# A change to a kernel

A Trainium2 kernel in raw Bass. Each change is traced through the code before it is run; then its result is given, and at the end why.

## The inputs

From the reference program:

~~~python
D_MODEL = 1024
BATCH = 1
SEQ = 1024
DEPTH = 1
DEC_BATCH = 8
DEC_SEQ = 8
PAST_LEN = 4096
PAGE_SIZE = 128
MLA_HEADS = 8
NOPE_DIM = 64
ROPE_DIM = 32
V_DIM = 64
Q_LORA = 384
KV_LORA = 256
MLA_WIDTH = MLA_HEADS * V_DIM
MLA_SCALE = (NOPE_DIM + ROPE_DIM) ** -0.5
ROPE_THETA = 10000.0
Q_BLOCK = 128
CONV_DIM = D_MODEL // 2
CONV_WIDTH = 3
MEM_LEN = 256
X_HEADS = 4
X_HEAD_DIM = 128
X_WIDTH = X_HEADS * X_HEAD_DIM
X_SCALE = X_HEAD_DIM ** -0.5
N_BRANCH = 3
NORM_EPS = 1e-6
DEEPNORM_ALPHA = (2 * DEPTH) ** 0.25
DEEPNORM_BETA = (8 * DEPTH) ** -0.25
NEG_INF = -1e30
SPLIT_SIZES = (Q_LORA, KV_LORA, ROPE_DIM, MLA_WIDTH,
               CONV_DIM, CONV_DIM, CONV_DIM, CONV_DIM,
               X_WIDTH, X_WIDTH, N_BRANCH * D_MODEL)
IN_COLS = int(sum(SPLIT_SIZES))
SPLIT_POINTS = tuple(int(v) for v in np.cumsum(SPLIT_SIZES)[:-1])
kernel_name = "hybrid_mla_shortconv_memxattn_step"
~~~

The reference program's inputs, by name, type and shape:

~~~text
x_prompt: float32 [1, 1024, 1024]
x_sample: float32 [8, 8, 1024]
mem_prompt: float32 [1, 256, 1024]
cache_ckv: float32 [1, 320, 128, 256]
cache_kr: float32 [1, 320, 128, 32]
cache_conv: float32 [1, 8, 2, 512]
cache_mem_k: float32 [1, 8, 256, 4, 128]
cache_mem_v: float32 [1, 8, 256, 4, 128]
page_table: int32 [8, 32]
w_in: float32 [1, 1024, 7328]
q_norm_g: float32 [1, 384]
kv_norm_g: float32 [1, 256]
w_uq: float32 [1, 384, 768]
w_uk: float32 [1, 256, 8, 64]
w_uv: float32 [1, 256, 8, 64]
conv_w: float32 [1, 3, 512]
w_mk: float32 [1, 1024, 512]
w_mv: float32 [1, 1024, 512]
w_p_mla: float32 [1, 512, 1024]
w_p_conv: float32 [1, 512, 1024]
w_p_x: float32 [1, 512, 1024]
w_o: float32 [1, 1024, 1024]
ln_g: float32 [1, 1024]
ln_b: float32 [1, 1024]
~~~

## The kernel

This version passes the check below. Parts that the changes do not touch are left out, as marked.

~~~python
from contextlib import ExitStack
import numpy as np
import concourse.bass as bass
from concourse import mybir
F32 = mybir.dt.float32
F32R = mybir.dt.float32r
I32 = mybir.dt.int32
ALU = mybir.AluOpType
ACT = mybir.ActivationFunctionType
AX = mybir.AxisListType.X
P = 128
BANK = 512
# ... lines 13 to 15 left out
SEQ, DECB, DECS, MEM = 1024, 8, 8, 256
CONV_W = 3
NS = DECB * DECS
T = SEQ + NS
# ... lines 20 to 55 left out
class Map:
    def __init__(self, nc, at):
        self.nc, self.at = nc, at
    def __call__(self, name, shape, dt=F32):
        n = 4
        for s in shape[1:]:
            n *= s
        t = self.nc.alloc_sbuf_tensor_at(name, shape, dt, offset=self.at)
# ... lines 64 to 112 left out
        sem = lambda n: k["sem"]("p1_" + n)
# ... lines 114 to 421 left out
        sem = lambda n: k["sem"]("p2_" + n)
# ... lines 423 to 611 left out
def prompt_attention(nc, ps, a, k, at):
# ... lines 613 to 617 left out
    PR, PT, LAG = 8, 4, 3
# ... lines 619 to 640 left out
    ring = []
    for g in range(NB + LAG):
        ring += chunks(g - LAG)[:2] + turns(g) + chunks(g - LAG)[2:]
    place = {r: p for p, r in enumerate(ring)}
    chunk_no = {r: c for c, r in enumerate([r for r in ring if r[0] == "chunk"])}
    turn_no = {r: c for c, r in enumerate([r for r in ring if r[0] == "turn"])}
# ... lines 647 to 652 left out
    with ExitStack() as c:
        sem = lambda n: k["sem"]("p3_" + n)
# ... lines 655 to 660 left out
        def wait_out(eng, item):
            if item[0] == "turn":
                eng.wait_ge(lo_done, turn_no[item] + 1)
            else:
                eng.wait_ge((pt_act, pt_dve)[chunk_no[item] % 2], chunk_no[item] // 2 + 1)
# ... lines 666 to 680 left out
        def _(pe):
            def turn(item):
                _, n, part = item
                p = place[item]
                if p >= 2:
                    wait_out(pe, ring[p - 2])
# ... lines 687 to 691 left out
            def turn_probs(item):
                _, g, m = item
                p = place[item]
                wait_out(pe, ring[p - 2])
# ... lines 696 to 790 left out
                if g < NB:
                    exp(2 * g)
                for item in turns(g):
                    high(item)
                for item in mine[1:]:
                    keep(item)
                if g > LAG:
                    keep_low(g - LAG - 1)
        @block.vector
        def _(dve):
            def lower(item):
                dve.wait_ge(hi_done, turn_no[item] + 1)
                src, hi, lo = turn_ends(item)
                dve.tensor_tensor(lo, src, f32(hi), ALU.subtract).then_inc(lo_done, 1)
            def keep(item):
                c = chunk_no[item]
                dve.wait_ge(turned, place[item] + 1)
                if c >= PT:
                    dve.wait_ge(valued, c - PT + 1)
                src, dst = chunk_ends(item)
                dve.tensor_copy(dst, src).then_inc(pt_dve, 1)
            def row_max(n):
                w, b = (units[n][1] + 1) * P, 2 * (n % 2)
                dve.wait_ge(scored, n + 1)
                if n >= PR:
                    dve.wait_ge(exped, n - PR + 1)
                src = ps[:, b:b + n_chunks(n), :].rearrange("p b w -> p (b w)")
                dve.tensor_reduce(nmax[:, n % PR:n % PR + 1], src[:, 0:w], AX, ALU.max, negate=True).then_inc(maxed, 1)
            def recip(n):
                dve.wait_ge(exped, n + 1)
                if n >= PR:
                    dve.wait_ge(normed, n - PR + 1)
                dve.reciprocal(rec[:, n % PR:n % PR + 1], tot[:, n % PR:n % PR + 1]).then_inc(recd, 1)
            def join(g):
                h, j = blocks[g]
                q0 = 0 if j else P
                out = k["y_mla"][(h % 2) * VD:(h % 2 + 1) * VD, h // 2, j * QB:(j + 1) * QB]
                dve.wait_ge(low_done, g + 1)
                if q0:
                    dve.tensor_copy(out[:, 0:q0], ps[0:VD, 6 + g % 2, 0:q0])
                dve.tensor_tensor(out[:, q0:QB], ps[0:VD, 6 + g % 2, q0:QB], low[:, g % 2, q0:QB],
                                  ALU.add).then_inc(y_done, 1)
            for g in range(NB + LAG + 1):
                mine = [item for item in chunks(g - LAG) if chunk_no[item] % 2 == 1]
                if 1 <= g <= NB:
                    recip(2 * g - 2)
                if g < NB:
                    row_max(2 * g)
                for item in mine[:1]:
                    keep(item)
                if 1 <= g <= NB:
                    recip(2 * g - 1)
                if g < NB:
                    row_max(2 * g + 1)
                for item in turns(g):
                    lower(item)
                for item in mine[1:]:
                    keep(item)
                if g > LAG:
                    join(g - LAG - 1)
        @block.gpsimd
        def _(pool):
            for n in range(NU):
                w = (units[n][1] + 1) * P
                pool.wait_ge(recd, n + 1)
                nc.gpsimd.tensor_scalar(pr[:, n % PR, 0:w], pr[:, n % PR, 0:w], rec[:, n % PR:n % PR + 1], None,
                                        ALU.mult).then_inc(normed, 1)
G = NPAGES // 4
NG = DECB * G
S, LAG, AHEAD, NAT, NSC, RAWR, IN_FLIGHT = 4, G, 6, G + 11, G + 4, 8, 4
def decode_space(nc, k, at):
    e = {}
    m = Map(nc, at)
    e["qlat"], e["qrope"] = m("p5_qlat", [P, CT, DECB, H * DECS]), m("p5_qrope", [P, DECB, H * DECS])
    e["mask"] = m("p5_mask", [H * DECS, DECB, NS])
    e["pages"], e["rows"] = m("p5_pages", [P, DECB * NPAGES], I32), m("p5_rows", [P, NG], I32)
    e["row_in"] = m("p5_row_in", [P, 1])
    e["raw_r"] = m("p5_rawr", [P, RAWR, 4 * ROPE])
    e["raw_r_end"] = m.at
    e["end"] = k["top"] + 4 * QT * H * QK - 16 * NAT * KVL
# ... lines 871 to 880 stand in the diff
    m = Map(nc, k["keys_at"])
    e["kT"], e["rT"] = m("p5_kT", [P, 2 * S, 4, KVL // 32, 32]), m("p5_rT", [P, 2 * S, 4, 32])
    return e
KEYS_EARLY = (7, 11, 15, 19, 23, 27, 32, 32)
# ... lines 885 to 899 stand in the diff
    s = n % NAT
    wait_pages(dve, e, n)
    return dve.transpose(e["kT"][:, key_slot(n)].rearrange("p a d w -> p (a d w)"),
                         e["raw_c"][:, s].rearrange("p a c -> p (a c)"))
def turn_rotary(dve, e, n):
    for x in (n, n + 1):
        wait_rotary(dve, e, x)
    s, x = n % RAWR, key_slot(n)
    return dve.transpose(e["rT"][:, x:x + 2].rearrange("p x a w -> p (x a w)"),
                         e["raw_r"][:, s:s + 2, :].rearrange("p x w -> p (x w)"))
def load_queries(sp, k, e, b):
    for i in range(4):
        sp.dma_start(e["q_rows"][32 * i:32 * (i + 1), b % 2, :, :], k["q_kept"][b]).then_inc(e["q_in"][b % 2], 16)
def gather_pages(nc, a, e, n):
    x = n - IN_FLIGHT
    if x >= 0:
        wait_pages(nc.gpsimd, e, x)
# ... lines 917 to 930 stand in the diff
    for j in range(4):
# ... lines 932 to 938 stand in the diff
                                 bass.IndirectOffsetOnAxis(e["rows"][:, n:n + 1], 0),
                                 bounds_check=32 * a["cache_ckv"].shape[1] - 1).then_inc(e["raw_r_in"][n % RAWR], 16)
def cross_prompt(nc, ps, a, k, at, e, clear_old):
    m = Map(nc, at)
    MT = MEM // P
    mem, memTh = k["mem"], m("p4_memTh", [P, KT, MEM], F32R)
    wuk, qlat, qrope = k["ukv"][:, 0], e["qlat"], e["qrope"]
    w = k["w_mk"], m("p4_w", [P, KT, XW])
    mkv = m("p4_mkv", [P, 2, MT, XW])
    kT = m("p4_kT", [P, XH, MEM])
    PR = 4
    pr, pt = m("p4_pr", [P, PR, MEM]), m("p4_pt", [P, 2, MT, BANK])
    wukT, qsT = m("p5_wukT", [NOPE, H, KVL]), m("p5_qsT", [NOPE, H, NS])
    nmax, tot, rec = m("p4_nmax", [P, PR]), m("p4_tot", [P, PR]), m("p4_rec", [P, PR])
    assert m.at <= k["dec_at"]
    m = Map(nc, e["end"])
    memTl = m("p4_memTl", [P, KT, MEM], F32R)
    wh, wl = m("p4_wh", [P, 2, KT, XW], F32R), m("p4_wl", [P, 2, KT, XW], F32R)
    assert m.at <= TOP - 4 * 2 * CT * H * VD
    KV_BANK, LAT_BANK, KT_BANK = ((7, 4), (5, 6)), (1, 2), (0, 3)
    units = [(4 * b + i, h) for b in range(NPT // 4) for h in range(XH) for i in range(4)]
    NU = len(units)
    k["y_x_rest"] = (*units[NU - 4], 5 + (NU // 4 - 1) % 2)
    with ExitStack() as c:
        sem = lambda n: k["sem"]("p4_" + n)
        w_got, out = sem("w_got"), k["stored"][1]
        got, pages_in, rows_done = sem("got"), sem("pages_in"), sem("rows_done")
        q_turned, q_kept, uk_turned, uk_kept = sem("q_turned"), sem("q_kept"), sem("uk_turned"), sem("uk_kept")
        lat_done, lat_kept = sem("lat_done"), sem("lat_kept")
        turned, kv_done, kv_kept = sem("turned"), sem("kv_done"), sem("kv_kept")
        mh_done, ml_done, wh_done, wk_low, wv_low = (sem("mh_done"), sem("ml_done"), sem("wh_done"), sem("wk_low"),
                                                     sem("wv_low"))
        k_turned, kt_done = sem("k_turned"), sem("kt_done")
        scored, maxed, exped, recd = sem("scored"), sem("maxed"), sem("exped"), sem("recd")
        normed, p_turned, pt_done = sem("normed"), sem("p_turned"), sem("pt_done")
        o_done, y_kept, q_stored = sem("o_done"), sem("y_kept"), sem("q_stored")
        block = c.enter_context(nc.Block())
        @block.sync
        def _(sp):
            sp.dma_start(e["pages"][:, :], a["page_table"].rearrange("(o b) n -> o (b n)", o=1)
                         .broadcast_to((P, DECB * NPAGES))).then_inc(pages_in, 16)
            sp.dma_start(e["row_in"][:, :], a["row_in"]).then_inc(pages_in, 16)
            sp.dma_start(w[1][:, :, :], a["w_mv"][0].rearrange("(t p) n -> p t n", p=P)).then_inc(w_got, 16)
            sp.dma_start(e["mask"][:, :, :], a["new_mask"]).then_inc(got, 16)
            sp.wait_ge(pages_in, 32)
            regs = [sp.alloc_register(f"early_page{j}") for j in range(4)]
            sp.wait_ge(lat_kept, 1)
            for t in range(CT):
                for z in range(4):
                    sp.dma_start(k["q_kept"][:, :, 4 * t + z, :].rearrange("b r w -> r b w"),
                                 qlat[32 * z:32 * (z + 1), t, :, :]).then_inc(q_stored, 16)
            for n in range(1, RAWR, 2):
                load_rotary(sp, a, e, regs, n)
            sp.wait_ge(q_stored, 16 * 4 * CT)
            for b in range(2):
                load_queries(sp, k, e, b)
            sp.wait_ge(kv_kept, 4)
            sp.dma_start(a["new_mem_k"][0, 0].rearrange("(t p) h d -> p t (h d)", p=P), mkv[:, 0]).then_inc(out, 16)
            sp.dma_start(a["new_mem_v"][0, 0].rearrange("(t p) h d -> p t (h d)", p=P), mkv[:, 1]).then_inc(out, 16)
            sp.wait_ge(got, 16)
            sp.wait_ge(out, 32)
        @block.tensor
        def _(pe):
            for t in range(KT):
                for j in range(MT):
                    last = pe.transpose(ps[:, t // 2, (t % 2) * MEM + j * P:(t % 2) * MEM + (j + 1) * P],
                                        mem[:, j, t * P:(t + 1) * P], k["ident"][:, :])
                if t % 2:
                    last.then_inc(turned, 1)
            def memory(kind, low, chunks):
                for t in chunks:
                    if t % 2 == 0:
                        pe.wait_ge(ml_done, 4 if kind else t // 2 + 1)
                    pe.wait_ge(low, t + 1)
                    for n, (x, w) in enumerate(((memTh, wh), (memTh, wl), (memTl, wh))):
                        for j in range(MT):
                            last = pe.matmul(ps[:, KV_BANK[kind][j], :], x[:, t, j * P:(j + 1) * P], w[:, kind, t, :],
                                             start=(t == 0 and n == 0), stop=(t == KT - 1 and n == 2))
                            if t == KT - 1 and n == 2:
                                last.then_inc(kv_done, 1)
# ... lines 1019 to 1128 left out
        def _(dve):
# ... lines 1130 to 1173 left out
            for n in range(NU + 1):
# ... lines 1175 to 1188 left out
                for x in [x for x, behind in enumerate(KEYS_EARLY) if behind == n]:
                    turn_key_group(dve, e, x)
                    if x % 2:
                        turn_rotary(dve, e, x - 1).then_inc(e["keys_done"], 1)
        @block.gpsimd
        def _(pool):
# ... lines 1195 to 1199 left out
            for n in range(0, RAWR, 2):
                gather_rotary(nc, a, e, n)
            pool.wait_ge(kv_done, 4)
            for n in range(NAT):
# ... lines 1204 to 1207 left out
X_PARTS = ((B11, T1, T2), (B21, T3), (B22, T4))
T_ORDER = (T1, T2, T3, T4)
X_BLOCK = 4 * KH * 2 * PW
def load_mem(sp, a, kv, b, done):
    for j, name in enumerate(("cache_mem_k", "cache_mem_v")):
        sp.dma_start(kv[:, j], a[name][0, b].rearrange("(t p) h d -> p t (h d)", p=P)).then_inc(done, 16)
def load_x(sp, k, late, blk, part):
    sp.dma_start(f32(late["x"][blk][part][:, :, :]), k["x_kept"][blk][part]).then_inc(late["x_in"][blk], 16)
def split_high(nc, act, e, n):
    blk = T_ORDER[n]
    hi, lo = e["x"][blk]
    act.wait_ge(e["x_in"][blk], e["x_all"][blk])
    nc.scalar.activation(hi[:, :, :], f32(lo[:, :, :]), ACT.Copy).then_inc(e["t_high"], 1)
def split_low(dve, e, n):
    hi, lo = e["x"][T_ORDER[n]]
    dve.wait_ge(e["t_high"], n + 1)
    dve.tensor_tensor(lo[:, :, :], f32(lo[:, :, :]), f32(hi[:, :, :]), ALU.subtract).then_inc(e["t_low"], 1)
def late_space(nc, k, e, at, dec_at):
    late = {}
    m = Map(nc, k["kv_at"])
    late["kv"] = m("p6_kv_early", [P, KV_EARLY, 2, MEM // P, XW])
    assert m.at <= k["dec_at"]
    m = Map(nc, at)
    late["q"] = m("p6_q", [P, DECB, XH, P // XH])
    assert m.at <= at + 4 * (2 * NT * ROPE + CT * NS + NS + KVL) == dec_at
    m = Map(nc, dec_at)
    late["kv_mid"] = m("p6_kv_mid", [P, KV_MID, 2, MEM // P, XW])
    late["kv_rest"] = m.at
    late["x_at"] = x_at = TOP - 14 * X_BLOCK
    late["x"] = [[Map(nc, x_at + X_AT[blk, part] * X_BLOCK)(f"p7_x{blk}_{part}", [P, KH, 2 * PW], F32R)
                  for part in range(2)] for blk in range(7)]
    x_in = [k["sem"](f"p7_x_in{z}") for z in range(3)]
    late["x_in"] = {blk: x_in[z] for z, part in enumerate(X_PARTS) for blk in part}
    late["x_all"] = {blk: 16 * sum(1 if b in T_ORDER else 2 for b in part) for part in X_PARTS for blk in part}
    late["t_high"], late["t_low"] = k["sem"]("p7_t_high"), k["sem"]("p7_t_low")
    def x_free(blk, part):
        lo = x_at + X_AT[blk, part] * X_BLOCK
        assert e["raw_r_end"] <= lo and lo + X_BLOCK <= e["end"] + 16 * NAT * KVL
        lo -= e["end"]
        slots = range(max(lo, 0) // (16 * KVL), (lo + X_BLOCK - 1) // (16 * KVL) + 1)
        return max(max(n for n in range(NG) if n % NAT == s) for s in slots) + 1
    late["x_free"] = x_free
    return late
def decode_attention(nc, ps, a, k, at, e, late, clear_old):
    R = H * DECS
    HK = BANK // 2
    NB = KVL // 32
    raw_c, raw_r, raw_in, raw_r_in = e["raw_c"], e["raw_r"], e["raw_in"], e["raw_r_in"]
    qlat, qrope, mask, wuv = e["qlat"], e["qrope"], e["mask"], k["ukv"][:, 1]
    q_rows, q_in = e["q_rows"], e["q_in"]
    kT, rT = e["kT"], e["rT"]
    m = Map(nc, at + 8 * S * P * (NB + 1))
    sc, zero = m("p5_sc", [P, NSC, HK]), m("p5_zero", [P, HK])
    sn = m("p5_sn", [R, 2, NS])
    pt = m("p5_pt", [P, 2, 2, 2, P])
    ptn = m("p5_ptn", [NS, 2, R])
    gmax, nmax, mh = m("p5_gmax", [P, 2, G + 2]), m("p5_nmax", [P, 2]), m("p5_mh", [P, 2])
    tots, tot, rec = m("p5_tots", [P, 2, G + 1]), m("p5_tot", [P, 2]), m("p5_rec", [P, 2])
    tlow, tsum = m("p5_tlow", [R, 2]), m("p5_tsum", [R, 2])
    on, pair_id = m("p5_on", [P, KVL]), m("p5_pair_id", [P, R])
    oT = m("p5_oT", [P, CT, H, NS])
    SIDE = 4
    def probs_at(p):
        return 5 + p // 2 % 2, pt[:, p // 2 % 2]
    def acc(b):
        return 0 if b == DECB - 1 else 7
    assert m.at <= k["kv_at"]
    with ExitStack() as c:
        sem = lambda n: k["sem"]("p5_" + n)
        keys_done, scored, s_done = e["keys_done"], sem("scored"), sem("s_done")
        side_turned, side_kept, cleared = sem("side_turned"), sem("side_kept"), sem("cleared")
        upper, shifted, low_max, maxed, exped = (sem("upper"), sem("shifted"), sem("low_max"), sem("maxed"),
                                                 sem("exped"))
        tot_done, tot_shift, tot_sum, rec_low, recd = (sem("tot_done"), sem("tot_shift"), sem("tot_sum"),
                                                       sem("rec_low"), sem("recd"))
        p_turned, pt_done, pv_done = sem("p_turned"), sem("pt_done"), sem("pv_done")
        o_normed, o_turned, o_placed = sem("o_normed"), sem("o_turned"), sem("o_placed")
        y_done, q6_clear = sem("y_done"), sem("q6_clear")
        block = c.enter_context(nc.Block())
        item = lambda b, g: b * (G + 1) + g
# ... lines 1288 to 1296 stand in the diff
                if n % G == 3 and b >= 2:
                    sp.wait_ge(scored, (b - 1) * G // S)
                    load_queries(sp, k, e, b)
                b, late_by = divmod(n - (NG - G - 3), 6)
                if 0 <= b < KV_EARLY and not late_by:
                    load_mem(sp, a, late["kv"][:, b], b, k["kv_early"][b])
            mid = list(range(KV_EARLY, KV_EARLY + KV_MID))
            for blk, part in X_EARLY:
                if mid and late["x_free"](blk, part) > NG - LAG:
                    sp.wait_ge(scored, NG // S)
                    for b in mid:
                        load_mem(sp, a, late["kv_mid"][:, b - KV_EARLY], b, k["kv_early"][b])
                    mid = []
                sp.wait_ge(pv_done, late["x_free"](blk, part))
                load_x(sp, k, late, blk, part)
        @block.tensor
        def _(pe):
            def turn_side(j):
                if j:
                    pe.wait_ge(side_kept, j)
                pe.wait_ge(exped, j * (G + 1) + 1)
                last = pe.transpose(ps[0:NS, SIDE, 0:R], sn[:, j % 2, :], k["ident"][0:R, 0:R])
                if 0 < j < DECB - 1:
                    last = turn_out(j - 1)
                last.then_inc(side_turned, 1)
            def turn_out(b):
                pe.wait_ge(o_normed, b + 1)
                for t in range(CT):
                    last = pe.matmul(ps[:, SIDE, (1 + t) * R:(2 + t) * R], on[:, t * P:(t + 1) * P], pair_id[:, :],
                                     start=True, stop=True)
                return last
            def scores(n, part):
                b, new = n // G, n % G == G - S
                x = key_slot(n)
                cols = lambda i, f: ps[f * R:(f + 1) * R, i, 0:S * 64].rearrange("p (x w a) -> p x a w", x=S, a=2)
                if 0 in part:
                    pe.wait_ge(q_in[b % 2], 64 * (b // 2 + 1))
                    pe.wait_ge(s_done, item(b, n % G))
                    pe.wait_ge(keys_done, n // 2 + 2)
                for d in part:
                    for f in range(2):
                        for i in range(4):
                            rows = slice(32 * i, 32 * (i + 1))
                            pe.matmul(cols(i, f), q_rows[rows, b % 2, d, :],
                                             kT[rows, x:x + S, 2 * f:2 * f + 2, d, :], start=(d == 0), stop=False,
                                             tile_position=(32 * i, f * R))
                if NB - 1 not in part:
                    return
                for f in range(2):
                    for i in range(4):
                        rows = slice(32 * i, 32 * (i + 1))
                        last = pe.matmul(cols(i, f), qrope[rows, b, :], rT[rows, x:x + S, 2 * f:2 * f + 2, :],
                                         start=False, stop=not (new and i == 0 and f == 0),
                                         tile_position=(32 * i, f * R))
                if new:
                    o = ps[0:R, 0, S * 64:S * 64 + NS]
                    for t in range(CT):
                        pe.matmul(o, qlat[:, t, b, :], k["cnT"][:, t, :], start=False, stop=False)
                    last = pe.matmul(o, qrope[0:ROPE, b, :], k["krT"][:, :], start=False, stop=True)
                last.then_inc(scored, 1)
            def turn_probs(p):
                pe.wait_ge(exped, p // G * (G + 1) + 3 + p % G)
                if p >= 4:
                    pe.wait_ge(pt_done, p // 2 - 1)
                for w in range(4):
                    last = pe.transpose(ps[:, probs_at(p)[0], w * P:(w + 1) * P], sc[:, (p + w // 2) % NSC, w % 2:HK:2],
                                        k["ident"][:, :])
                last.then_inc(p_turned, 1)
            def values(n):
                b, g = n // G, n % G
                pe.wait_ge(pt_done, n // 2 + 1)
                to, held = acc(b), probs_at(n - n % 2)[1]
                if g == 0:
                    pe.wait_ge(side_kept, b + 1)
                    if 0 < b < DECB - 1:
                        pe.wait_ge(o_normed, b)
                    pe.matmul(ps[0:R, to, 0:KVL], ptn[:, b % 2, :], k["cn"][:, :], start=True, stop=False)
                for f in range(2):
                    for e in range(2):
                        last = pe.matmul(ps[e * R:(e + 1) * R, to, 0:KVL], held[:, n % 2, f, e * R:(e + 1) * R],
                                         raw_c[:, n % NAT, 2 * e + f, :], start=(g == 0 and f == 0 and e == 1),
# ... lines 1378 to 1383 left out
            for n in range(0, NG, S):
# ... lines 1385 to 1399 left out
            turn_probs(NG - G)
            for p in range(NG - G, NG, 2):
                if p + 2 < NG:
                    turn_probs(p + 2)
                pair(p)
                if p == NG - G:
# ... lines 1406 to 1467 left out
        def _(dve):
            def keys(n):
                if n >= 2 * S:
                    dve.wait_ge(scored, (n - 2 * S) // S + 1)
                turn_key_group(dve, e, n)
                turn_key_group(dve, e, n + 1)
                turn_rotary(dve, e, n).then_inc(keys_done, 1)
            def keys_at(n):
                if n <= S:
                    return ((2 * S, 2 * S + 2), (3 * S,))[n // S]
                return [x for x in (n + AHEAD, n + AHEAD + 2) if x < NG]
            def keep_scores(n):
                b, g = n // G, n % G
                it = item(b, g)
                dve.wait_ge(scored, n // S + 1)
# ... lines 1483 to 1487 left out
                src = ps[:, 0:4, n % S * 64:(n % S + 1) * 64]
                dve.tensor_tensor_reduce(by_row(sc[:, n % NSC, :]), src, by_row(zero[:, :]), 1.0, -3e38, ALU.add, ALU.max,
                                         gmax[:, b % 2, g:g + 1]).then_inc(s_done, 1)
                if g == G - 1:
# ... lines 1492 to 1498 left out
                        dve.wait_ge(p_turned, (b - 2) * G // 2 + 1)
                    dve.tensor_tensor_reduce(sn[:, s, :], ps[0:R, 0, S * 64:S * 64 + NS], mask[:, b, :], 1.0, -3e38,
                                             ALU.add, ALU.max, gmax[0:R, s, G:G + 1]).then_inc(s_done, 1)
                    dve.wait_ge(upper, b + 1)
                    if b >= 2:
                        dve.wait_ge(low_max, b - 1)
                    dve.tensor_copy(gmax[0:R, s, G + 1:G + 2], mh[R:P, s:s + 1]).then_inc(shifted, 1)
                    dve.wait_ge(shifted, b + 1)
                    dve.wait_ge(s_done, it + 1)
                    if b >= 2:
                        dve.wait_ge(exped, (b - 1) * (G + 1))
                    dve.tensor_reduce(nmax[0:R, s:s + 1], gmax[0:R, s, :], AX, ALU.max, negate=True).then_inc(low_max, 1)
                    dve.wait_ge(low_max, b + 1)
                    dve.tensor_copy(nmax[R:P, s:s + 1], nmax[0:R, s:s + 1]).then_inc(maxed, 1)
            def probs(p):
                bank, held = probs_at(p)
                dve.wait_ge(p_turned, p // 2 + 1)
                dve.wait_ge(pv_done, p - 2)
                dve.tensor_copy(held.rearrange("p g f w -> p (g f w)"), ps[:, bank, :]).then_inc(pt_done, 1)
            def total(b):
                s = b % 2
                one = lambda x, lo, hi: x[lo:hi, s:s + 1]
                dve.wait_ge(exped, (b + 1) * (G + 1))
                if b >= 2:
                    dve.wait_ge(tot_shift, b - 1)
                    dve.wait_ge(o_normed, b - 1)
                dve.tensor_reduce(tot[:, s:s + 1], tots[:, s, :], AX, ALU.add).then_inc(tot_done, 1)
                dve.wait_ge(tot_done, b + 1)
                dve.tensor_copy(one(tlow, 0, R), one(tot, R, P)).then_inc(tot_shift, 1)
                dve.wait_ge(tot_shift, b + 1)
                dve.tensor_tensor(one(tsum, 0, R), one(tot, 0, R), one(tlow, 0, R), ALU.add).then_inc(tot_sum, 1)
                dve.wait_ge(tot_sum, b + 1)
                dve.reciprocal(one(rec, 0, R), one(tsum, 0, R)).then_inc(rec_low, 1)
                dve.wait_ge(rec_low, b + 1)
                dve.tensor_copy(one(rec, R, P), one(rec, 0, R)).then_inc(recd, 1)
            def side(j):
                dve.wait_ge(side_turned, j + 1)
                dve.tensor_copy(ptn[:, j % 2, :], ps[0:NS, SIDE, 0:R]).then_inc(side_kept, 1)
            def finish(b):
                dve.wait_ge(pv_done, (b + 1) * G)
                dve.wait_ge(recd, b + 1)
                dve.tensor_scalar(on[:, :], ps[:, acc(b), 0:KVL], rec[:, b % 2:b % 2 + 1], None, ALU.mult).then_inc(o_normed, 1)
            def place_out(b):
                dve.wait_ge(o_turned, b - DECB + 3)
                for to, src in out_cols(b):
                    last = dve.tensor_copy(to, src)
                last.then_inc(o_placed, 1)
            dve.memset(zero[:, :], 0.0)
            dve.tensor_copy(pair_id[0:R, :], k["ident"][0:R, 0:R])
            dve.tensor_copy(pair_id[R:P, :], k["ident"][R:P, R:P])
            dve.memset(tots[:, :, :], 0.0).then_inc(cleared, 1)
            dve.wait_ge(cleared, 1)
            for n in range(0, NG, S):
                p = n - LAG
                if p >= 0 and p % G == S:
                    total(p // G)
                early_keys = keys_at(n)[:1] if n % G == S and n > S else []
                for x in early_keys:
                    keys(x)
                for x in range(n, n + S):
                    keep_scores(x)
                for x in keys_at(n)[len(early_keys):]:
                    keys(x)
            side(DECB - 1)
            for p in range(NG - G, NG, 2):
                probs(p)
                if p == NG - G:
                    finish(DECB - 2)
                if p == NG - G + 2:
                    place_out(DECB - 2)
                if p == NG - G + 4:
                    total(DECB - 1)
            finish(DECB - 1)
            place_out(DECB - 1)
            dve.wait_ge(pv_done, NG)
            q6 = late["q"]
            dve.memset(q6[:, :, :, :], 0.0).then_inc(q6_clear, 1)
            dve.wait_ge(q6_clear, 1)
            for h in range(XH):
                dve.tensor_copy(q6[:, :, h, 0:DECS], k["qx_s"][:, h, :].rearrange("p (b s) -> p b s", s=DECS))
# ... lines 1579 to 1585 stand in the diff
                        gather_pages(nc, a, e, x)
                for x in range(n + AHEAD + S, n + AHEAD + 2 * S):
                    if RAWR <= x < NG:
                        pool.wait_ge(keys_done, (x - RAWR) // 2 + 1)
                        gather_rotary(nc, a, e, x)
            clear_old()
BRANCHES = (2, 0, 1)
def merge_groups():
    groups = []
    for j in (0, 2):
        groups += [("c", 1, j, C_C + j * P), ("h", 1, j, C_H + j * P), ("b", 1, j, C_B + j * P), ("z", 1, j, C_ZC + j * P)]
    for br, z0 in ((2, C_ZX), (0, C_ZM)):
        groups += [("z", br, j, z0 + j * P) for j in (0, 2)]
    for br in BRANCHES:
        groups += [("gate", br, d, C_G + br * D + d * P) for d in range(0, KT, 2)]
    return groups
NGRP, NPROD, NW, RAW, RST = 24, 7, 3, 3, 7
X_OF = (B11, T1, T2, B21, T3, B22, T4)
A11, S1, S2, A12, S3, S4, A22 = range(NPROD)
NQ1 = NGRP * NPROD
NJ = 3 * KT
NQ = NQ1 + NJ
RU1, RU2 = 2 * NGRP, 2 * NGRP + NJ // 2
def merge_space(nc, k, at, late):
    e = dict(late)
    m = Map(nc, at)
    e["slab_at"] = m.at
    m.at += 4 * T
    e["wr_at"] = m.at
    e["wr"] = m("p7_wr", [P, RAW, KH, 2 * P])
    e["w"] = m("p7_w", [P, NW, 2, KH, P], F32R)
    e["rest_at"] = m.at
    e["sums"] = [m("p7_sum0", [P, KH, P])]
    e["s1"], e["p5"], e["u2"] = m("p7_s1", [P, 2, PW]), m("p7_p5", [P, 2, PW]), m("p7_u2", [P, 2, PW])
    e["slots"] = m("p7_slots", [P, RST, 2, PW])
    e["co"] = m("p7_co", [P, 2, T])
    e["sums"].append(m("p7_sum1", [P, KH, P]))
    e["ccT"], e["cw"] = m("p7_ccT", [P, 4, 2 * DECB]), m("p7_cw", [P, CONV_W, 4])
    e["cw_end"] = m.at
    e["st"] = m("p7_st", [P, 4, 2 + 2 * DECB])
    e["pd"] = [m(f"p7_pd{z}", [P, DECB, 2 + DECS]) for z in range(2)]
    assert m.at <= late["x_at"]
    e["pp"] = [Map(nc, k["small_at"])("p7_pp0", [P, 2 + SEQ]), Map(nc, e["slab_at"])("p7_pp1", [P, 2 + SEQ])]
    e["w_got"] = [k["sem"](f"p7_w_in{j}") for j in range(RAW)]
    e["s_done"], e["w_hi"], e["w_lo"] = k["sem"]("p7_s_done"), k["sem"]("p7_w_hi"), k["sem"]("p7_w_lo")
    return e
def raw_unit(a, groups, n):
    if n < RU1:
        col = groups[n // 2][3]
        w = a["w_in"][0][n % 2 * KH * P:(n % 2 + 1) * KH * P, col:col + 2 * P]
    else:
        br, d = BRANCHES[(n - RU1) // 4], (n - RU1) % 4
        w = a[("w_p_mla", "w_p_conv", "w_p_x")[br]][0][:, 2 * d * P:2 * (d + 1) * P]
    return w.rearrange("(t p) c -> p t c", p=P)
def load_raw(sp, a, e, groups, n):
    sp.dma_start(e["wr"][:, n % RAW], raw_unit(a, groups, n)).then_inc(e["w_got"][n % RAW], 16)
def raw_half(e, n, col):
    return e["wr"][:, n % RAW, :, col * P:(col + 1) * P]
def w_source(e, q):
    if q >= NQ1:
        return raw_half(e, RU1 + (q - NQ1) // 2, (q - NQ1) % 2)
    g, i = divmod(q, NPROD)
    if i in (S1, S3):
        return e["sums"][0][:, :, :]
    if i in (S2, S4):
        return e["sums"][1][:, :, :]
    return {A11: raw_half(e, 2 * g, 0), A12: raw_half(e, 2 * g + 1, 0), A22: raw_half(e, 2 * g + 1, 1)}[i]
def wait_raw(eng, e, n):
    eng.wait_ge(e["w_got"][n % RAW], 16 * (n // RAW + 1))
def wait_source(eng, e, q):
    if q >= NQ1:
        wait_raw(eng, e, RU1 + (q - NQ1) // 2)
        return
    g, i = divmod(q, NPROD)
    if i in (A11, A12, A22):
        wait_raw(eng, e, 2 * g + (i != A11))
    else:
        eng.wait_ge(e["s_done"], 4 * g + (S1, S2, S3, S4).index(i) + 1)
def w_high(nc, act, e, q):
    wait_source(act, e, q)
# ... lines 1666 to 1725 left out
        sem = lambda n: k["sem"]("p6_" + n)
# ... lines 1727 to 1883 left out
def merge(nc, ps, a, k, e):
# ... lines 1885 to 1890 left out
    slabs = lambda name, places, shape, dt=F32: [Map(nc, at)(f"{name}{n}", shape, dt) for n, at in enumerate(places)]
# ... lines 1892 to 1899 left out
    ring = slabs("p7_ring", ring_at, [P, T])
# ... lines 1901 to 1925 left out
    slot0 = [4 * sum(n_slots[kind] for kind in kinds[:g]) for g in range(NGRP)]
# ... lines 1927 to 1944 left out
    with ExitStack() as c:
        sem = lambda n: k["sem"]("p7_" + n)
# ... lines 1947 to 1968 left out
        def wait_slot(eng, g, o, second=0):
            s = slot_of(g, o, second)
            if kinds[g] != "gate":
                if s >= RST:
                    eng.wait_ge(used, s - RST + 1)
            elif s < RST:
                eng.wait_ge(used, USED)
            else:
                eng.wait_ge(g_out[s % RST], 16 * (s // RST))
        def wait_gates(eng, places):
            for z in places:
                eng.wait_ge(g_out[z], 16 * sum(s % RST == z for s in range(4 * (NGRP - GATES))))
# ... lines 1981 to 1985 left out
        def wait_dest(eng, g, o):
            if kinds[g] == "c":
                if groups[g][2]:
                    eng.wait_ge(u_out[tile_half(o)[0]], 16)
            else:
                wait_slot(eng, g, o)
        @block.sync
        def _(sp):
# ... lines 1994 to 2005 left out
            def load_gate(p):
# ... lines 2007 to 2011 left out
                if bi < 2:
# ... lines 2013 to 2016 left out
                    sp.dma_start(ring[p % 4][:, :], k["g_kept"][BRANCHES[bi], d]).then_inc(ring_in[p % 4], 16)
# ... lines 2018 to 2279 left out
        def _(dve):
# ... lines 2281 to 2412 left out
            for p in range(NJ):
                bi, d = divmod(p, KT)
                for n, (t0, tn) in enumerate(PIECES):
# ... lines 2416 to 2421 left out
                    else:
                        dve.wait_ge(ring_in[p % 4], 16 * (p // 4 + 1))
                        gate = ring[p % 4][:, t0:t0 + tn]
# ... lines 2425 to 2542 left out
        before = len(sems)
# ... lines 2544 to 2570 left out
_INS = ["x_prompt", "x_sample", "mem_prompt", "cache_ckv", "cache_kr", "cache_conv", "cache_mem_k", "cache_mem_v",
# ... lines 2572 to 2577 left out
def kernel(**inputs):
# ... lines 2579 to 2584 left out
    for name, x in arrays.items():
        a[name] = nc.dram_tensor(name, x.shape, mybir.dt.from_np(x.dtype), kind="ExternalInput").ap()
    for name, shape in _OUTS:
        a[name] = nc.dram_tensor(name, shape, F32, kind="ExternalOutput").ap()
# ... lines 2589 to 2591 left out
~~~

## The check

Each version is built for the chip and then run in the instruction-level simulator with its race detector on. The run must end, and the outputs must be finite and agree with the reference within bounds. A version can fail by a data race, a semaphore race, a deadlock, NaN or inf, wrong values, a read of memory that it has not written, or a refusal by the build. The simulator fills memory that was never written with NaN and refuses most reads of bytes that still belong to an earlier tile.

## Change 1, to the kernel above

~~~diff
--- before.py
+++ after.py
@@ -871,10 +871,10 @@
     assert m.at <= e["end"]
     m = Map(nc, e["end"])
     e["raw_c"] = m("p5_rawc", [P, NAT, 4, KVL])
-    e["raw_in"] = [k["sem"](f"p5_raw_in{j}") for j in range(8)]
+    e["raw_in"] = [k["sem"](f"p5_raw_in{j}") for j in range(5)]
     e["raw_r_in"] = [k["sem"](f"p5_raw_r_in{j}") for j in range(RAWR)]
-    e["direct_in"] = [k["sem"](f"p5_direct_in{j}") for j in range(4)]
-    e["first_r_in"] = [k["sem"](f"p5_first_r_in{j}") for j in range(RAWR // 2)]
+    e["direct_in"] = [k["sem"](f"p5_direct_in{j}") if j in (1, 2, 3, 5, 6, 7, 10, 14) else None for j in range(16)]
+    e["first_r_in"] = k["sem"]("p5_first_r_in")
     e["q_rows"] = Map(nc, k["q_rows_at"])("p5_q_rows", [P, 2, KVL // 32, H * DECS])
     e["q_in"] = [k["sem"](f"p5_q_in{j}") for j in range(2)]
     e["keys_done"] = k["sem"]("p5_keys_done")
@@ -885,15 +885,18 @@
 def key_slot(n):
     return (n + S) % (2 * S)
 def direct(n):
-    return n >= NAT and n % 2 == 1
+    return n >= NAT and n % 4 != 0
+def direct_ring(n):
+    return 8 if n % 2 else 16
 def wait_pages(eng, e, n):
     if direct(n):
-        eng.wait_ge(e["direct_in"][n // 2 % 4], 64 * sum(direct(x) for x in range(n % 8, n + 1, 8)))
+        ring = direct_ring(n)
+        eng.wait_ge(e["direct_in"][n % ring], 64 * sum(direct(x) for x in range(n % ring, n + 1, ring)))
     else:
-        eng.wait_ge(e["raw_in"][n % 8], 16 * sum(not direct(x) for x in range(n % 8, n + 1, 8)))
+        eng.wait_ge(e["raw_in"][n % 5], 16 * sum(not direct(x) for x in range(n % 5, n + 1, 5)))
 def wait_rotary(eng, e, n):
     if n % 2 and n < RAWR:
-        eng.wait_ge(e["first_r_in"][n // 2], 64)
+        eng.wait_ge(e["first_r_in"], 64 * RAWR // 2)
     else:
         eng.wait_ge(e["raw_r_in"][n % RAWR], 16 * (n // RAWR + (0 if n % 2 else 1)))
 def turn_key_group(dve, e, n):
@@ -917,14 +920,14 @@
     rows_in = a["cache_ckv"].rearrange("o n (p a) c -> (o n p) (a c)", a=4)
     nc.gpsimd.indirect_dma_start(e["raw_c"][:, n % NAT, :, :].rearrange("p a c -> p (a c)"), None, rows_in,
                                  bass.IndirectOffsetOnAxis(e["rows"][:, n:n + 1], 0),
-                                 bounds_check=32 * a["cache_ckv"].shape[1] - 1).then_inc(e["raw_in"][n % 8], 16)
+                                 bounds_check=32 * a["cache_ckv"].shape[1] - 1).then_inc(e["raw_in"][n % 5], 16)
 def load_pages(sp, a, e, regs, n):
     sp.load(regs, e["pages"][0:1, 4 * n:4 * n + 4])
     for j in range(4):
         page = sp.snap(regs[j], min_val=0, max_val=a["cache_ckv"].shape[1] - 1)
         sp.dma_start(e["raw_c"][32 * j:32 * (j + 1), n % NAT, :, :].rearrange("p a c -> p (a c)"),
                      a["cache_ckv"][0, bass.ds(page, 1)].rearrange("o (p a) c -> (o p) (a c)", a=4)
-                     ).then_inc(e["direct_in"][n // 2 % 4], 16)
+                     ).then_inc(e["direct_in"][n % direct_ring(n)], 16)
 def load_rotary(sp, a, e, regs, n):
     s = n % RAWR
     sp.load(regs, e["pages"][0:1, 4 * n:4 * n + 4])
@@ -932,7 +935,7 @@
         page = sp.snap(regs[j], min_val=0, max_val=a["cache_kr"].shape[1] - 1)
         sp.dma_start(e["raw_r"][32 * j:32 * (j + 1), s, :],
                      a["cache_kr"][0, bass.ds(page, 1)].rearrange("o (p a) c -> (o p) (a c)", a=4)
-                     ).then_inc(e["first_r_in"][n // 2], 16)
+                     ).then_inc(e["first_r_in"], 16)
 def gather_rotary(nc, a, e, n):
     rows_in = a["cache_kr"].rearrange("o n (p a) c -> (o n p) (a c)", a=4)
     nc.gpsimd.indirect_dma_start(e["raw_r"][:, n % RAWR, :], None, rows_in,
@@ -1288,9 +1291,10 @@
         @block.sync
         def _(sp):
             regs = [sp.alloc_register(f"page{j}") for j in range(4)]
-            for n in range(RAWR + 1, NG, 2):
-                sp.wait_ge(keys_done, (n - RAWR) // 2 + 1)
-                if n >= NAT:
+            for n in range(RAWR + 1, NG):
+                if n % 2:
+                    sp.wait_ge(keys_done, (n - RAWR) // 2 + 1)
+                if direct(n):
                     sp.wait_ge(pv_done, n - NAT + 1)
                     load_pages(sp, a, e, regs, n)
                 b = n // G
@@ -1579,7 +1583,7 @@
         @block.gpsimd
         def _(pool):
             for n in range(-S, NG, S):
-                for x in range(n + G, n + G + S, 2):
+                for x in range(n + G, n + G + S, 4):
                     if NAT <= x < NG:
                         pool.wait_ge(scored, n // S + 1)
                         pool.wait_ge(pv_done, x - NAT + 1)
~~~

### Trace

1. The diff, in order.
 - `raw_in` shrinks from 8 to 5 semaphores. `direct_in` becomes a 16-entry list with semaphores at 1, 2, 3, 5, 6, 7, 10, 14. `first_r_in` becomes one semaphore.
 - `direct(n)` now takes every n >= NAT except multiples of four. `direct_ring` gives 8 (odd) or 16 (even), and the targets in `wait_pages` and `wait_rotary` follow.
 - `gather_pages`, `load_pages` and `load_rotary` increment the new semaphores.
 - The sync loop in `decode_attention` visits every n from 9. The keys wait stays on odd n, and the load is under `direct(n)`.
 - The pool loop steps by 4 rather than 2.
 Touched: `raw_c` slots n % NAT, `raw_r`, the page semaphores. No shape or PSUM bank changes.

2. Constants: 4096 / 128 gives NPAGES = 32, so G = 8, NG = 64, S = 4, LAG = 8, NAT = 19, RAWR = 8, IN_FLIGHT = 4. Semaphores go from 8 + 4 + 4 = 16 to 5 + 8 + 1 = 14, so the count falls.

3. Is each page loaded exactly once? The first pool loop is `for n in range(NAT)`, groups 0..18; its body is partly left out. The later one is `range(n + G, n + G + S, 4)`, so x = n + 8 only, with n a multiple of 4: x = 20 at n = 12, 24 at n = 16, up to 60 at n = 52. `direct` on the sync queue takes 19, 21, 22, 23, 25, 26, 27, ... 61, 62, 63. The two sets are disjoint and fill 19..63.

4. Could an index hit a `None`? Odd direct n use n % 8: 19 gives 3, 21 gives 5, 23 gives 7, 25 gives 1. Even direct n are 2 mod 4 and use n % 16: 22 gives 6, 26 gives 10, 30 gives 14, 34 gives 2, 38 gives 6 again. All eight exist, and odd and even never share one.

5. Direct targets. Each load adds 4 x 16 = 64. For 19: `range(3, 20, 8)` is 3, 11, 19, one direct, target 64. For 27: 128. For 34: 2, 18, 34, one direct, 64. For 38: 6, 22, 38, two direct, 128. For 62: 14, 30, 46, 62, three direct, 192. Each matches what is issued.

6. The Trainium skill's DMA page warns that two in-flight DMAs sharing a semaphore can satisfy a threshold before the earlier one has landed. Can two generations be in flight on one direct semaphore? For odd n, sync first waits `keys_done >= (n - RAWR) // 2 + 1`: at n = 27 that is 10, ten pairs, groups 0..19. DVE has therefore passed `wait_pages(19)`. For even n the last keys wait is at n - 1: at n = 38 it is (37 - 8) // 2 + 1 = 15, groups 0..29, which includes 22. A ring of 8 would have needed 30, not covered; the ring is 16. At n = 62, the wait at 61 is 27, groups 0..53, covering 46. Every earlier full count has been consumed.

7. Five gather semaphores. Initially issuing n waits for n - 4. Issued in sequence, n = 5 has waited for 1 and, before that, at n = 4, for 0, so a residue mod 5 is free when reused. The odd case is the seam: pool skips 19, so at n = 20 it waits for 16 and never directly for 15, while 20 and 15 both use `raw_in[0]`. Is 15 still in flight? Before x = 20 the pool waits `scored >= 12 // 4 + 1` = 4. The fourth `scored` is `scores(12)`, which waited `keys_done >= 8`, groups 0..15. DVE passed `wait_pages(15)` at 64 before that, so the increment from 20 is ordered after it.

8. Gather targets later. Residue 0: 0, 5, 10, 15, 20, 40, 60, so 20 targets 80, 40 targets 96, 60 targets 112. Residue 1: 1, 6, 11, 16, 36, 56. Residue 2: 2, 7, 12, 17, 32, 52. Residue 3: 3, 8, 13, 18, 28, 48. Residue 4: 4, 9, 14, 24, 44. The sum skips direct groups such as 25 and 30, so targets equal issued gathers. The pool wait for n - 4 lands on multiples of four: 24 waits for 20 (80), 28 waits for 24. Multiples of four never become direct. Reuse by 24 of the semaphore of 14 comes after `scored >= 5`, which covers group 19.

9. Slot reuse by the moved loads. Page 22 writes slot 3 after `pv_done >= 4`, so `values(3)` has read it. The old pool path also waited on `scored`; does dropping it expose DVE's transpose of group 3? `values(3)` waits `pt_done`, behind `exped`, `s_done`, `scored` and `keys_done`, so that transpose has finished. The landed old gather is ordered by the same chain. Slot 5 for page 62 (62 % 19 = 5) waits `pv_done >= 44`, the values of group 43, which is also slot 5. Each load still has all four 32-partition quarters and its full 64-count wait.

10. Registers: the one queue that owns `regs` reloads them in order, and `load_pages` snaps after each load. Page numbers lie in `e["pages"]` since the earlier block. The form is the one odd groups use already; only more of them are issued.

11. Rotary: `load_rotary` runs for 1, 3, 5, 7, giving 4 x 64 = 256. `64 * RAWR // 2` is 256. Four loads share a semaphore, but every wait takes the whole total, so no partial count is trusted. No printed sync wait between those four loads depends on a key turn, so asking for all four before `turn_rotary(dve, e, 0)` cannot close a cycle. Odd n >= 8 keep `raw_r_in` at n // 8.

12. Deadlock from sync's longer list? Waits rise: 21 needs `pv_done` 3, 22 needs 4, 23 needs 5. The even wait is always weaker than the next odd page load's. DVE turns 22 in its n = 16 trip, after values 0..3; with LAG 8 those belong to PE trip n = 8. For 62: DVE trip n = 56, while `values(43)` falls about PE trip 48. `load_queries` at n = 27 sits behind `pv_done` 9, as it did; page 26 adds only 8. The PE body is partly left out, but these even thresholds equal those the pool had.

13. Extra even trips in the tail of the sync body: `n % G == 3` needs odd n. `n - 53` divisible by 6 also needs odd n, 53 and 59. No query or memory load is duplicated. For even n from 10 to 18 nothing is issued.

14. Weighing: the riskiest change is the gather of 20 sharing `raw_in[0]` with 15 when pool no longer waits for 15 by its own in-flight rule; `pool.wait_ge(scored, n // S + 1)` closes it. The even direct reuse closes by the ring of 16 plus the preceding odd keys wait. Left-out users of these semaphores are the remaining doubt. The forecast is a pass.

Verdict before the run: it passes the check (chance of passing: 90 in 100).

### Result

The version passed the check. It also gave the right result on a Trainium2 chip.

## Why change 1 passed

A near version failed with a semaphore race:

~~~text
SemaphoreRace: SP (I-6265) increments semaphore 199:p5_direct_in6 from 64 to 80 and is not ordered after DVE (I-9343)'s wait for it >= 64, which can be met by SP (I-6076) (incremented it to 16), SP (I-6083) (incremented it to 32), SP (I-6090) (incremented it to 48), SP (I-6097) (incremented it to 64) and also by SP (I-6083) (incremented it to 32), SP (I-6090) (incremented it to 48), SP (I-6097) (incremented it to 64) and this update: on hardware the wait may pass after either.
~~~

From that version to this one:

~~~diff
--- before.py
+++ after.py
@@ -874,5 +874,5 @@
     e["raw_in"] = [k["sem"](f"p5_raw_in{j}") for j in range(5)]
     e["raw_r_in"] = [k["sem"](f"p5_raw_r_in{j}") for j in range(RAWR)]
-    e["direct_in"] = [k["sem"](f"p5_direct_in{j}") if j % 4 else None for j in range(8)]
+    e["direct_in"] = [k["sem"](f"p5_direct_in{j}") if j in (1, 2, 3, 5, 6, 7, 10, 14) else None for j in range(16)]
     e["first_r_in"] = k["sem"]("p5_first_r_in")
     e["q_rows"] = Map(nc, k["q_rows_at"])("p5_q_rows", [P, 2, KVL // 32, H * DECS])
@@ -887,7 +887,10 @@
 def direct(n):
     return n >= NAT and n % 4 != 0
+def direct_ring(n):
+    return 8 if n % 2 else 16
 def wait_pages(eng, e, n):
     if direct(n):
-        eng.wait_ge(e["direct_in"][n % 8], 64 * sum(direct(x) for x in range(n % 8, n + 1, 8)))
+        ring = direct_ring(n)
+        eng.wait_ge(e["direct_in"][n % ring], 64 * sum(direct(x) for x in range(n % ring, n + 1, ring)))
     else:
         eng.wait_ge(e["raw_in"][n % 5], 16 * sum(not direct(x) for x in range(n % 5, n + 1, 5)))
@@ -925,5 +928,5 @@
         sp.dma_start(e["raw_c"][32 * j:32 * (j + 1), n % NAT, :, :].rearrange("p a c -> p (a c)"),
                      a["cache_ckv"][0, bass.ds(page, 1)].rearrange("o (p a) c -> (o p) (a c)", a=4)
-                     ).then_inc(e["direct_in"][n % 8], 16)
+                     ).then_inc(e["direct_in"][n % direct_ring(n)], 16)
 def load_rotary(sp, a, e, regs, n):
     s = n % RAWR
~~~

The change could most easily break where an even page load reuses a `direct_in` semaphore. The sync queue waits on `keys_done` only for odd n, so an even load has just the wait of n - 1.

The near version used `n % 8`. Pages 22 and 30 then shared `p5_direct_in6`. Before page 30 the last keys wait is that of n = 29, `(29 - 8) // 2 + 1` = 11 pairs, groups 0..21. DVE's `wait_pages` for 22 needs 64 and was not covered; page 30's own `pv_done` 12 did not order it either. The message names this: SP going "from 64 to 80", unordered after DVE's wait for >= 64, most likely page 30's first quarter against the wait for page 22.

`return 8 if n % 2 else 16` puts page 30 on semaphore 14, and page 38 is the next on 6. The wait at n = 37 is for 15 pairs, groups 0..29, which includes 22. Odd pages keep ring 8, because their own keys wait covers n - 8.

The deciding rule, from the message: an increment that a wait did not count but that could help to meet it must be ordered after that wait, or after the increments that the wait counted. The Trainium skill's DMA page gives the hardware ground: two DMAs in flight on one semaphore can fill each other's count.

The trace in hindsight. Step 6 decided it: it computed the keys wait at n - 1 and saw that a ring of 8 fails for even pages (38 would need 30, while only 0..29 are covered), which is the near version's fault one turn of the ring later. Step 14 ranks the gather of 20 above the even ring, though the near run failed on the ring; its closing argument for 20 holds, with `scored` 4 giving `keys_done` 8 and groups 0..15. Steps 3 and 12 lean on left-out pool and PE lines. The pass settles the doubt about other users of these semaphores in the simulator, and the chip run gave the right result.

To carry over. When DMA loads of a new index class join a queue that waits on consumer progress only for another class, compute for each new load which earlier user of its semaphore that older wait covers, and check that the reuse distance is long enough for the semaphore's last user to be among those covered.
